# Hybrid attention and HGRN2 layer: one of the seven intra-chunk pieces moved from the Vector to the Scalar engine, with schedule steps and projection waits rearranged to suit

A Trainium2 kernel in raw Bass, reviewed for correctness before it was run.

## The reference

~~~python
import jax, jax.numpy as jnp
from jax import lax
import numpy as np
D_MODEL = 1024
BATCH = 1
SEQ = 512
DEPTH = 1
N_META = 16
ATTN_HEADS = 8
ATTN_HEAD_DIM = 64
ATTN_WIDTH = ATTN_HEADS * ATTN_HEAD_DIM
IDX_HEADS = 8
IDX_HEAD_DIM = 64
IDX_SCALE = (IDX_HEADS ** -0.5) * (IDX_HEAD_DIM ** -0.5)
ATTN_SCALE = ATTN_HEAD_DIM ** -0.5
TOPK_MAX = 256
Q_BLOCK = 128
HGRN_HEADS = 4
HGRN_KEY_DIM = 128
HGRN_VAL_DIM = 128
HGRN_WIDTH = HGRN_HEADS * HGRN_VAL_DIM
CHUNK = 64
MIX_WIDTH = ATTN_WIDTH + HGRN_WIDTH
IN_WIDTH = 4 * ATTN_WIDTH + IDX_HEADS * IDX_HEAD_DIM + IDX_HEAD_DIM + IDX_HEADS + 4 * HGRN_WIDTH
ROPE_THETA = 500000.0
ROPE_FRACTION = 4
EPS = 1e-6
kernel_name = "hymba_dsa_hgrn2_hybrid"
def rms_norm(x, g):
    xf = x.astype(jnp.float32)
    y = xf * lax.rsqrt(jnp.mean(xf * xf, axis=-1, keepdims=True) + EPS)
    return (y * g.astype(jnp.float32)).astype(x.dtype)
def layer_norm(x, g, b):
    xf = x.astype(jnp.float32)
    mu = jnp.mean(xf, axis=-1, keepdims=True)
    var = jnp.mean((xf - mu) ** 2, axis=-1, keepdims=True)
    y = (xf - mu) * lax.rsqrt(var + EPS)
    return (y * g.astype(jnp.float32) + b.astype(jnp.float32)).astype(x.dtype)
def rope_tables(T, head_dim):
    r = head_dim // ROPE_FRACTION
    half = r // 2
    inv = ROPE_THETA ** (-jnp.arange(half, dtype=jnp.float32) * 2.0 / r)
    ang = jnp.arange(T, dtype=jnp.float32)[:, None] * inv[None, :]
    return jnp.cos(ang)[:, None, :], jnp.sin(ang)[:, None, :]
def partial_rope(x, cos, sin):
    d = x.shape[-1]
    r = d // ROPE_FRACTION
    half = r // 2
    x1 = x[..., :half].astype(jnp.float32)
    x2 = x[..., half:r].astype(jnp.float32)
    rot = jnp.concatenate([x1 * cos - x2 * sin, x2 * cos + x1 * sin], axis=-1)
    return jnp.concatenate([rot.astype(x.dtype), x[..., r:]], axis=-1)
def split_columns(proj):
    sizes = [ATTN_WIDTH] * 4 + [IDX_HEADS * IDX_HEAD_DIM, IDX_HEAD_DIM, IDX_HEADS] + [HGRN_WIDTH] * 4
    points = np.cumsum(sizes)[:-1].tolist()
    return jnp.split(proj, points, axis=-1)
def sparse_attention(aq, ak, av, iq, ik, iw, idx_k_g, idx_k_b):
    B, T, _ = aq.shape
    S = T - N_META
    cos, sin = rope_tables(T, ATTN_HEAD_DIM)
    q = partial_rope(aq.reshape(B, T, ATTN_HEADS, ATTN_HEAD_DIM), cos, sin)
    k = partial_rope(ak.reshape(B, T, ATTN_HEADS, ATTN_HEAD_DIM), cos, sin)
    v = av.reshape(B, T, ATTN_HEADS, ATTN_HEAD_DIM)
    icos, isin = rope_tables(T, IDX_HEAD_DIM)
    qi = partial_rope(iq.reshape(B, T, IDX_HEADS, IDX_HEAD_DIM), icos, isin)
    ki = partial_rope(layer_norm(ik, idx_k_g, idx_k_b)[:, :, None, :], icos, isin)[:, :, 0, :]
    q_m, k_m, v_m = q[:, :N_META], k[:, :N_META], v[:, :N_META]
    s_m = jnp.einsum('bqhd,bkhd->bhqk', q_m, k_m).astype(jnp.float32) * ATTN_SCALE
    meta_causal = jnp.tril(jnp.ones((N_META, N_META), dtype=bool))
    s_m = jnp.where(meta_causal[None, None], s_m, -jnp.inf)
    p_m = jax.nn.softmax(s_m, axis=-1).astype(v.dtype)
    o_m = jnp.einsum('bhqk,bkhd->bqhd', p_m, v_m)
    q_r, k_r, v_r = q[:, N_META:], k[:, N_META:], v[:, N_META:]
    qi_r, ki_r, iw_r = qi[:, N_META:], ki[:, N_META:], iw[:, N_META:]
    n_blocks = S // Q_BLOCK
    topk = min(TOPK_MAX, S // 4)
    key_pos = jnp.arange(S)
    def to_blocks(a):
        return jnp.moveaxis(a.reshape((B, n_blocks, Q_BLOCK) + a.shape[2:]), 1, 0)
    def block_fn(args):
        blk, qb, qib, wb = args
        r = blk * Q_BLOCK + jnp.arange(Q_BLOCK)
        rel = jax.nn.relu(jnp.einsum('bqhd,bsd->bqhs', qib, ki_r))
        score = jnp.einsum('bqhs,bqh->bqs', rel, wb).astype(jnp.float32) * IDX_SCALE
        admissible = key_pos[None, :] <= r[:, None]
        score = jnp.where(admissible[None], score, -jnp.inf)
        _, sel = lax.top_k(score, topk)
        valid = sel <= r[None, :, None]
        k_sel = jax.vmap(lambda kb, ib: kb[ib])(k_r, sel)
        v_sel = jax.vmap(lambda vb, ib: vb[ib])(v_r, sel)
        s_sel = jnp.einsum('bqhd,bqkhd->bhqk', qb, k_sel).astype(jnp.float32) * ATTN_SCALE
        s_sel = jnp.where(valid[:, None], s_sel, -jnp.inf)
        s_meta = jnp.einsum('bqhd,bmhd->bhqm', qb, k_m).astype(jnp.float32) * ATTN_SCALE
        p = jax.nn.softmax(jnp.concatenate([s_meta, s_sel], axis=-1), axis=-1).astype(v.dtype)
        return (jnp.einsum('bhqm,bmhd->bqhd', p[..., :N_META], v_m)
                + jnp.einsum('bhqk,bqkhd->bqhd', p[..., N_META:], v_sel))
    o_r = lax.map(block_fn, (jnp.arange(n_blocks), to_blocks(q_r), to_blocks(qi_r), to_blocks(iw_r)))
    o_r = jnp.moveaxis(o_r, 0, 1).reshape(B, S, ATTN_HEADS, ATTN_HEAD_DIM)
    return jnp.concatenate([o_m, o_r], axis=1).reshape(B, T, ATTN_WIDTH)
def hgrn2(hq, hf, hi, lower_bound):
    B, T, _ = hq.shape
    f32 = jnp.float32
    q = jax.nn.silu(hq.astype(f32)).reshape(B, T, HGRN_HEADS, HGRN_KEY_DIM)
    f = lower_bound + (1.0 - lower_bound) * jax.nn.sigmoid(hf.astype(f32))
    log_f = jnp.log(f).reshape(B, T, HGRN_HEADS, HGRN_KEY_DIM)
    k = (1.0 - f).reshape(B, T, HGRN_HEADS, HGRN_KEY_DIM)
    v = hi.astype(f32).reshape(B, T, HGRN_HEADS, HGRN_VAL_DIM)
    pad = (-N_META) % CHUNK
    padw = ((0, 0), (pad, 0), (0, 0), (0, 0))
    q, log_f, k, v = [jnp.pad(a, padw) for a in (q, log_f, k, v)]
    Tp = T + pad
    n_chunks = Tp // CHUNK
    def chunks(a):
        return a.reshape(B, n_chunks, CHUNK, HGRN_HEADS, a.shape[-1]).transpose(1, 0, 3, 2, 4)
    causal = jnp.tril(jnp.ones((CHUNK, CHUNK), dtype=bool))[None, None, :, :, None]
    def step(state, xs):
        qc, kc, vc, gc = xs
        b = jnp.cumsum(gc, axis=2)
        diff = b[:, :, :, None, :] - b[:, :, None, :, :]
        decay = jnp.exp(jnp.where(causal, diff, -jnp.inf))
        a = jnp.einsum('bhtd,bhsd,bhtsd->bhts', qc, kc, decay)
        o = jnp.einsum('bhts,bhsv->bhtv', a, vc) + jnp.einsum('bhtd,bhdv->bhtv', qc * jnp.exp(b), state)
        b_last = b[:, :, -1]
        state = (jnp.exp(b_last)[..., None] * state
                 + jnp.einsum('bhsd,bhsv->bhdv', kc * jnp.exp(b_last[:, :, None, :] - b), vc))
        return state, o
    s0 = jnp.zeros((B, HGRN_HEADS, HGRN_KEY_DIM, HGRN_VAL_DIM), f32)
    _, o = lax.scan(step, s0, (chunks(q), chunks(k), chunks(v), chunks(log_f)))
    o = o.transpose(1, 0, 3, 2, 4).reshape(B, Tp, HGRN_HEADS, HGRN_VAL_DIM)
    return o[:, pad:].astype(hq.dtype)
def hybrid_mixer(h, w_in, idx_k_g, idx_k_b, attn_norm_g, lower_bound, hgrn_norm_g, w_out):
    B, T, _ = h.shape
    proj = jnp.einsum('btd,de->bte', h, w_in)
    aq, ak, av, ag, iq, ik, iw, hq, hf, hi, hg = split_columns(proj)
    o_attn = sparse_attention(aq, ak, av, iq, ik, iw, idx_k_g, idx_k_b)
    o_attn = rms_norm(o_attn, attn_norm_g) * jax.nn.silu(ag)
    o_hgrn = rms_norm(hgrn2(hq, hf, hi, lower_bound), hgrn_norm_g).reshape(B, T, HGRN_WIDTH)
    o_hgrn = o_hgrn * jax.nn.silu(hg)
    mixed = jnp.concatenate([o_attn, o_hgrn], axis=-1)
    return jnp.einsum('bte,ed->btd', mixed, w_out)
def setup_inputs(seed: int = 0) -> dict:
    key = jax.random.key(seed)
    ks = jax.random.split(key, 12)
    f32 = jnp.float32
    return {
        "x": jax.random.normal(ks[0], (BATCH, SEQ, D_MODEL), f32),
        "meta_tokens": jax.random.normal(ks[1], (N_META, D_MODEL), f32),
        "mix_norm": 1.0 + 0.05 * jax.random.normal(ks[2], (DEPTH, D_MODEL), f32),
        "w_in": jax.random.normal(ks[3], (DEPTH, D_MODEL, IN_WIDTH), f32) * D_MODEL ** -0.5,
        "idx_k_norm_g": 1.0 + 0.05 * jax.random.normal(ks[4], (DEPTH, IDX_HEAD_DIM), f32),
        "idx_k_norm_b": 0.02 * jax.random.normal(ks[5], (DEPTH, IDX_HEAD_DIM), f32),
        "attn_out_norm": 1.0 + 0.05 * jax.random.normal(ks[6], (DEPTH, ATTN_WIDTH), f32),
        "hgrn_lb_logits": 0.5 * jax.random.normal(ks[7], (DEPTH + 1, HGRN_WIDTH), f32),
        "hgrn_out_norm": 1.0 + 0.05 * jax.random.normal(ks[8], (DEPTH, HGRN_VAL_DIM), f32),
        "w_out": jax.random.normal(ks[9], (DEPTH, MIX_WIDTH, D_MODEL), f32) * MIX_WIDTH ** -0.5,
        "final_norm": 1.0 + 0.05 * jax.random.normal(ks[10], (D_MODEL,), f32),
    }
def reference(x, meta_tokens, mix_norm, w_in, idx_k_norm_g, idx_k_norm_b, attn_out_norm,
              hgrn_lb_logits, hgrn_out_norm, w_out, final_norm):
    B = x.shape[0]
    meta = jnp.broadcast_to(meta_tokens.astype(x.dtype)[None], (B, N_META, D_MODEL))
    h = jnp.concatenate([meta, x], axis=1)
    lower_bounds = jnp.cumsum(jax.nn.softmax(hgrn_lb_logits.astype(jnp.float32), axis=0), axis=0)
    for l in range(DEPTH):
        h = h + hybrid_mixer(rms_norm(h, mix_norm[l]), w_in[l], idx_k_norm_g[l], idx_k_norm_b[l],
                             attn_out_norm[l], lower_bounds[l], hgrn_out_norm[l], w_out[l])
    y = rms_norm(h, final_norm)
    return y[:, N_META:]
_drawn_inputs = setup_inputs
def setup_inputs(seed=0):
    import zlib
    import numpy as np
    out = dict(_drawn_inputs(seed))
    spreads = {}
    factors = {'attn_out_norm': 3.068, 'hgrn_lb_logits': 2.737, 'hgrn_out_norm': 2.949}
    for name, (base, spread) in spreads.items():
        noise = np.random.default_rng([zlib.crc32(name.encode()), seed]).standard_normal(out[name].shape)
        drawn = base * np.exp(spread * noise) if base else spread * noise
        out[name] = __import__('jax').numpy.asarray(drawn.astype(out[name].dtype))
    for name, factor in factors.items():
        out[name] = (out[name] * factor).astype(out[name].dtype)
    return out
~~~

## The kernel before

This version passed the check below.

Parts that the change does not touch are left out, as marked.

~~~python
from contextlib import ExitStack
import numpy as np
import concourse.bass as bass
from concourse import mybir
ACT = mybir.ActivationFunctionType
ALU = mybir.AluOpType
AX = mybir.AxisListType
F32 = mybir.dt.float32
F32R = mybir.dt.float32r
U8 = mybir.dt.uint8
P = 128
SEQ, D, NMETA = 512, 1024, 16
HEADS, HD = 8, 64
AW = HEADS * HD
GH, GK = 4, 128
TILES = SEQ // P
META = TILES
KC = D // P
QUARTERS = 4
KQ = KC // QUARTERS
TOPK = min(256, SEQ // 4)
RAW, RING, PROBS = 3, 6, 4
LEVELS = 7
TOP_OPS = 9
LAG = 5
INF_LEVEL = LEVELS
EPS = 1e-6
ATTN_SCALE = HD ** -0.5
IDX_SCALE = (8 ** -0.5) * (64 ** -0.5)
NEG = -1.0e30
TAKEN = -3.0e38
IKW = 72
GROUPS = {
# ... lines 34 to 46 left out
ORDER = list(GROUPS)
def row_chunk(g, k):
    return (k + KC // 2) % KC if g in ("o0", "o1") else k
def level_tables():
# ... lines 51 to 65 left out
    pieces = [s == t] + [level == l for l in (4, 3, 2, 1, 0)]
    kept = np.stack(pieces, 1).astype(np.float32)
    return sums, after, kept
PIECES = 7
BLOCKS = [(0, 64, 64, 128), (0, 32, 32, 64), (64, 96, 96, 128)]
def rope_tables():
    half = HD // 4 // 2
    inv = np.float32(500000.0) ** (-np.arange(half, dtype=np.float32) * np.float32(2.0) / np.float32(2 * half))
    pos = np.zeros((P, TILES + 1), np.float32)
    for t in range(TILES):
# ... lines 76 to 80 left out
def schedule():
    s = []
    def proj(g, i):
        s.append(("proj", g, GROUPS[g][2][i]))
    def weights(g, *qs):
        s.extend(("weights", g, q) for q in qs)
    def group(g, between=None):
        units = GROUPS[g][2]
        nxt = ORDER[ORDER.index(g) + 1] if g != ORDER[-1] else None
        between, last = between or {}, len(s)
        for i in range(len(units)):
            if nxt:
                weights(nxt, *[q for q in range(2) if i == max(0, min(q + 1, len(units) - 2))])
            if i == len(units) - 1 and nxt:
                n = len(s) - last
                s.insert(last + (n * 2 // 3 if i else n), ("weights", nxt, 2))
                s.append(("weights", nxt, 3))
            proj(g, i)
            last = len(s)
            s.extend(between.get(i, []))
    def gates(t, hp, levels):
        return [("gate", t, hp, l) for l in levels]
    def turn(t, hp):
        last = (t, hp) == (TILES - 1, 1)
        nt, nhp = (t, 1) if hp == 0 else (t + 1, 0)
        out = [("piece", t, hp, 0)]
        if hp == 1 and not last:
            out += [("kT", nt)]
        out += [("piece", t, hp, 1), ("piece", t, hp, 2)]
        if hp == 0 and t:
            out += [("state", t - 1)]
        out += gates(t, hp, [3, 2, 1, 0, INF_LEVEL])
        if last:
            return out + [("piece", t, hp, j) for j in range(3, PIECES)] + [("out", t), ("mixH", t)]
        if hp == 1:
            out += [("suffix", t)]
        out += [("decay", nt, nhp, 1)]
        for j in range(3, PIECES):
            out += [("piece", t, hp, j)]
            if j < PIECES - 1:
                out += gates(nt, nhp, [LEVELS + 2 - j])
        out += [("decay", nt, nhp, 0)]
        if hp == 0 and t:
            out += [("mixH", t - 1)]
        if hp == 1:
            out += [("out", t)]
        return out
    def index(b):
        return [("index", b, h) for h in range(8)]
    def attend(first, last):
        out = []
        for n in range(first, last):
            b, h = divmod(n, HEADS)
            if b < TILES:
                out.append(("probT", b, h))
            ahead, ah = divmod(n + 3, HEADS)
            if ahead < TILES:
                if ah == 0:
                    out.append(("meta", ahead))
                out.append(("score", ahead, ah))
                if ah == HEADS - 1:
                    out.append(("pmeta", ahead))
            if n:
                pb, ph = divmod(n - 1, HEADS)
                if pb < TILES:
                    out.append(("pv", pb, ph))
                if ph == HEADS - 3:
                    out.append(("metaT", pb))
                if ph == HEADS - 1:
                    out.append(("attn", pb))
                if ph == 1 and pb:
                    out.append(("mixA", pb - 1))
                if ph == 2 and pb:
                    out.append(("mixT", pb - 1, 0))
        return out
    rounds = [(kind, r, b) for r in range(TOPK // 8) for kind in ("find", "take") for b in range(1, TILES)]
    def top(n, steps=()):
        out, steps, n = [], list(steps), min(n, len(rounds))
        for i in range(n):
            out.append(rounds.pop(0))
            out += steps[len(steps) * i // n:len(steps) * (i + 1) // n]
        return out + (steps if n == 0 else [])
    s += [("norm", 0), ("hT", 0, 0)]
    weights("hf", 0)
    s += [("hT", 0, 1), ("norm", 1)]
    weights("hf", 1, 2)
    s += [("hT", 1, 0), ("hT", 1, 1), ("norm", 2)]
    weights("hf", 3)
    s += [("floor", 0)]
    group("hf", {0: [("hT", 2, 0), ("hT", 2, 1), ("norm", 3), ("floor", 1)],
                 1: [("hT", 3, 0), ("hT", 3, 1), ("norm", META), ("gate f", 0)],
                 2: [("gate f", 1), ("hT", META, 0), ("hT", META, 1)], 3: [("gate f", 2), ("gate f", 3)],
                 4: [("gate f", META)]})
    group("ikw", {0: [("ikT",)]})
    logs = [("log", t) for t in GROUPS["hf"][2]]
    group("iq", {0: [logs[0], ("kiT",), ("ropeT", "iq", 1)],
                 1: [logs[1], ("ropeT", "iq", 2)] + index(1),
                 2: [logs[2], ("ropeT", "iq", 3)] + index(2)[0:4]})
    T = TOP_OPS
    group("hi", {0: [logs[3]] + index(2)[4:], 1: [logs[4]] + index(3)[0:4], 2: index(3)[4:], 3: top(T), 4: top(T)})
    group("hq", {0: top(T, [("suffix", META), ("kT", 0)]), 1: top(T, [("state", META)]),
                 2: top(T, [("decay", 0, 0, 1), ("decay", 0, 0, 0)]),
                 3: top(T, gates(0, 0, [6, 5, 4]))})
    group("hg", {0: turn(0, 0), 1: turn(0, 1), 2: turn(1, 0), 3: turn(1, 1)})
    group("ag", {0: turn(2, 0), 1: turn(2, 1), 2: turn(3, 0), 3: turn(3, 1)})
    group("ak", {0: top(T) + [("ropeT", "ak", META)], 1: top(T) + [("ropeT", "ak", 0)],
                 2: top(T) + [("ropeT", "ak", 1)], 3: top(T) + [("ropeT", "ak", 2)], 4: top(96)})
    group("aq", {0: [("biases",), ("ropeT", "ak", 3)], 1: [("ropeT", "aq", 0)], 2: [("ropeT", "aq", 1)], 3: [("ropeT", "aq", 2)]})
    group("av", {0: [("ropeT", "aq", 3), ("meta", 0), ("score", 0, 0), ("score", 0, 1), ("score", 0, 2)],
# ... lines 190 to 195 left out
SCHEDULE = schedule()
FILL = {"meta": 4, "kiT": 8, "ropeT": 2, "out": 2, "decay": 0.5, "state": 1, "index": 1, "score": 1,
        "probT": 1, "pv": 1, "metaT": 1, "attn": 1, "mixT": 1, "ikT": 1, "suffix": 1,
        "pieces": (0.6, 0.6, 1.2, 1, 1, 1.3, 1.3)}
def fill_before(step, part):
    if step[0] == "piece":
        return FILL["pieces"][step[3]]
    return FILL.get(step[0], 0)
def tensor_order():
    order, between = [], []
    for step in SCHEDULE:
        if step[0] == "proj":
            _, g, t = step
            needs = {}
            for i, (s, _) in enumerate(between):
                if s[0] == "hT" and (s[1] == t or g in ("hq", "ikw")) or g in ("o0", "o1") and s == ("mixT", t, 1):
                    needs[0] = i + 1
                if g in ("o0", "o1") and s == ("mixT", t, 0):
                    needs[KC // 2] = min(i + 1 + LAG, len(between))
            first = needs.get(0, 0)
            order += between[:first]
            between = between[first:]
            want = np.cumsum([fill_before(*s) for s in between])
            done = 0
            for k in range(KC):
                while k and done < needs.get(k, 0) - first:
                    order.append(between[done])
# ... lines 223 to 234 left out
TENSOR_ORDER = tensor_order()
# ... lines 236 to 242 left out
class Banks:
# ... lines 244 to 257 left out
    def wait_freed(self, eng, key):
        eng.wait_ge(self.free[self.bank[key]], self.turn[key] + 1)
    def freed(self, key):
        return self.free[self.bank[key]]
def units():
    return [s[1:] for s in SCHEDULE if s[0] == "proj"]
def hymba_layer(nc, x, meta_tokens, mix_norm, w_in, idx_g, idx_b, attn_g, lb_logits, hgrn_g, w_out,
                final_g, t_ident, t_cos, t_sin, t_sums, t_after, t_kept, t_causal, out):
    with ExitStack() as ctx:
        def sb(name, shape, dt=F32, where=ctx):
            return where.enter_context(nc.sbuf_tensor(name, shape, dt))
        def sem(name):
            return ctx.enter_context(nc.semaphore(name))
# ... lines 271 to 316 left out
        with ExitStack() as r2:
# ... lines 318 to 322 left out
            E = sb("E", [P, LEVELS + 1, 2, P], where=r2)
            q_inf = sb("q_inf", [P, GH, P], where=r2)
            A = sb("A", [P, GH, P], where=r2)
            S = sb("S", [P, GH, GK], where=r2)
            hkT = sb("hkT", [P, GH, P], where=r2)
            k_end = sb("k_end", [P, 512], where=r2)
        with ExitStack() as r2:
            kT = sb("kT", [P, 4, SEQ], where=r2)
            kmT = sb("kmT", [P, 4, 2 * NMETA], where=r2)
            V = sb("V", [P, TILES, 512], where=r2)
# ... lines 333 to 346 left out
        bank = [ctx.enter_context(nc.psum_tensor(f"bank{i}", [P, 512], F32)) for i in range(8)]
# ... lines 348 to 467 left out
        def _(sp):
            def load_x(t):
                r = rows_of(t)
                n = norms.n[t]
                if n >= 3:
                    tr.wait_full(sp, ("hT", norms.keys[n - 3], 1))
                src = meta_tokens if t == META else x[0, t * P:(t + 1) * P, :]
                sp.dma_start(x_t[0:r, n % 3, :], src).then_inc(s_xin[t], 16)
            def load_w(n):
                g, q = quarters.keys[n]
# ... lines 478 to 505 left out
            for n in range(5, len(quarters.keys)):
                load_w(n)
                if quarters.keys[n] == ("o0", 0):
                    pj.wait_freed(sp, ("av", META))
                    sp.wait_ge(s_vzero, 2)
                    for h in range(HEADS):
                        sp.dma_start(V_meta[h * NMETA:(h + 1) * NMETA, h * HD:(h + 1) * HD],
                                     v_row[:, h * HD:(h + 1) * HD]).then_inc(s_vm, 16)
                    sp.dma_start(fb[:], final_g.rearrange("(o c) -> o c", o=1).broadcast_to([P, D])).then_inc(s_fb, 16)
                if quarters.keys[n] == ("hg", 1):
                    sp.wait_ge(s_acc, rels.at((3, 7)))
                    sp.dma_start(gain_a[:], attn_g[0:1, :].broadcast_to([P, 512])).then_inc(s_gains, 16)
                    sp.dma_start(gain_h[:], hgrn_g[0:1, :].broadcast_to([P, GK])).then_inc(s_gains, 16)
                if quarters.keys[n] == ("ikw", 3):
                    tr.wait_full(sp, ("hT", META, 1))
                    sp.dma_start(idx_gb[:, 0, :], idx_g[0:1, :].broadcast_to([P, 64])).then_inc(s_idxg, 16)
                    sp.dma_start(idx_gb[:, 1, :], idx_b[0:1, :].broadcast_to([P, 64])).then_inc(s_idxg, 16)
                if quarters.keys[n] == ("o0", 3):
                    sp.wait_ge(s_mixH, 4)
# ... lines 525 to 531 left out
        def _(pool):
            steps = [0]
            def link(ins):
                steps[0] += 1
                ins.then_inc(s_p, 1)
                pool.wait_ge(s_p, steps[0])
            def rstd(dst, src, scale, done, r=P, eps=EPS):
                link(pool.tensor_scalar(dst, src, scale, eps, ALU.mult, ALU.add))
                pool.tensor_tensor(dst, dst, mhalf[0:r, 0:dst.shape[1]], ALU.pow).then_inc(done, 1)
            link(pool.memset(mhalf, -0.5))
            pool.memset(A[:, :, :], 0.0).then_inc(s_azero, 1)
            for step in SCHEDULE:
# ... lines 544 to 579 left out
                elif kind == "proj" and step[1:] == ("ak", META):
                    sd.wait_full(pool, ("decay", 3, 1, 0, 1))
                    pool.memset(kmT[:, :, :], 0.0).then_inc(s_vzero, 1)
                    tr.wait_full(pool, ("kT", 3))
                    pool.wait_ge(s_X, gates.at((3, 1, INF_LEVEL)))
                    pool.wait_ge(s_kend, suffixes.at(2))
# ... lines 586 to 595 left out
        def _(act):
            steps = [0]
            def link(ins):
                steps[0] += 1
                ins.then_inc(s_a, 1)
                act.wait_ge(s_a, steps[0])
            act.dma_start(gb[:], mix_norm[0:1, :].broadcast_to([P, D])).then_inc(s_gb, 16)
            act.dma_start(ident[:], t_ident).then_inc(s_ident, 16)
            def weights_hi(g, q):
# ... lines 605 to 610 left out
            def unit(g, t):
# ... lines 612 to 616 left out
                if g in ("hf", "hq", "hg", "ag"):
                    wait_temp(act, u)
                    pj.wait_full(act, u)
                    ins = act.activation(temp_of(u), src[0:r, :], ACT.Tanh, scale=0.5)
                    ins.then_inc(pj.freed(u) if g == "hf" else s_tanh, 1)
                elif g == "hi":
                    pj.wait_full(act, u)
                    act.activation(hv[0:r, t, :], src[0:r, :], ACT.Copy).then_inc(pj.freed(u), 1)
                elif g == "av":
                    pj.wait_full(act, u)
                    act.wait_ge(s_mixH, 4)
                    dst = v_row[:, :] if t == META else V[:, t, :]
                    act.activation(dst, src[0:r, :], ACT.Copy).then_inc(pj.freed(u), 1)
                elif g == "ikw":
                    pj.wait_full(act, u)
                    act.activation(ikT[0:IKW, :], src[0:IKW, :], ACT.Copy).then_inc(pj.freed(u), 1)
                else:
                    n = ropes.n[u]
                    if n >= 2:
                        tr.wait_full(act, ("ropeT",) + ropes.keys[n - 2])
                    pj.wait_full(act, u)
                    act.activation(rows[0:r, n % 2, :], src[0:r, :], ACT.Copy).then_inc(pj.freed(u), 1)
            for step in SCHEDULE:
                kind = step[0]
# ... lines 641 to 651 left out
                elif kind == "hT":
# ... lines 653 to 656 left out
                    act.activation(hT_hi[:, 4 * half:4 * half + 4, cols_of(t)],
                                   b[:, :].rearrange("p (k t) -> p k t", k=4)[:, :, 0:r], ACT.Copy).then_inc(s_hhi, 1)
                elif kind == "weights":
                    weights_hi(*step[1:])
                elif kind == "proj":
                    unit(*step[1:])
                elif kind == "log":
                    t = step[1]
                    r = rows_of(t)
                    if hfs.n[t] == 0:
                        act.wait_ge(s_staged, 48)
                        act.activation(sums[:, :, :].rearrange("p l t -> p (l t)"), staged[:, 0:1024], ACT.Copy)
                        act.activation(after[:], staged[:, 1024:1152], ACT.Copy)
                    act.wait_ge(s_fk, hfs.at(t))
                    link(act.activation(f_of(t), f_of(t), ACT.Ln))
                    act.activation(g_hi[0:r, t, :], f_of(t), ACT.Copy).then_inc(s_ghi, 1)
                elif kind == "ikT":
                    tr.wait_full(act, step)
                    act.activation(ik_row[:, :, :], bank[tr.bank[step]][:, 0:TILES * IKW]
                                   .rearrange("p (t c) -> p t c", t=TILES), ACT.Copy).then_inc(tr.freed(step), 1)
                elif kind == "kiT":
                    tr.wait_full(act, step)
                    act.activation(kiT[:, :], bank[tr.bank[step]][:, :], ACT.Copy).then_inc(tr.freed(step), 1)
                elif kind == "ropeT":
                    _, g, t = step
                    b4 = bank[tr.bank[step]][:, :].rearrange("p (j t) -> p j t", j=4)
                    tr.wait_full(act, step)
                    if g == "iq":
                        ins = act.activation(qiT[:, :, (t - 1) * P:t * P], b4, ACT.Copy)
                    elif g == "aq":
                        ins = act.activation(qT[:, :, t * P:(t + 1) * P], b4, ACT.Copy)
                    elif t == META:
                        act.wait_ge(s_vzero, 2)
                        act.activation(kmT[0:HD, :, 0:NMETA], b4[0:HD, :, 0:NMETA], ACT.Copy)
                        ins = act.activation(kmT[HD:P, :, NMETA:2 * NMETA], b4[HD:P, :, 0:NMETA], ACT.Copy)
                    else:
                        ins = act.activation(kT[:, :, t * P:(t + 1) * P], b4, ACT.Copy)
                    ins.then_inc(tr.freed(step), 1)
                elif kind == "index":
                    _, b, h = step
# ... lines 697 to 699 left out
                    sd.wait_full(act, step)
                    w = (b + 1) * P
                    act.activation(rel[:, n % 2, 0:w], bank[sd.bank[step]][:, 0:w], ACT.Relu)\
                        .then_inc(sd.freed(step), 1)
                elif kind == "kT":
                    t = step[1]
                    tr.wait_full(act, step)
                    if kTs.n[t]:
                        mi.wait_full(act, ("piece", t - 1, 1, 0))
                        act.wait_ge(s_X, gates.at((t - 1, 1, INF_LEVEL)))
                    act.activation(hkT[:, :, :], bank[tr.bank[step]][:, :].rearrange("p (h t) -> p h t", h=GH),
                                   ACT.Copy).then_inc(tr.freed(step), 1)
                elif kind == "decay":
                    _, t, hp, half = step
                    n = pairs.n[(t, hp)]
                    if n:
                        mi.wait_full(act, ("piece",) + pairs.keys[n - 1] + (2 if half else PIECES - 1,))
                        act.wait_ge(s_X, gates.at(pairs.keys[n - 1] + (INF_LEVEL,)))
                    for i in range(2):
                        key = step + (i,)
                        sd.wait_full(act, key)
                        act.activation(E[:, 4 * half:4 * half + 4, i, :],
                                       bank[sd.bank[key]][:, :].rearrange("p (l t) -> p l t", l=4), ACT.Exp)\
                            .then_inc(sd.freed(key), 1)
                elif kind == "suffix":
                    t = step[1]
                    r = rows_of(t)
                    mi.wait_full(act, step)
                    if suffixes.n[t]:
                        mi.wait_full(act, ("state", suffixes.keys[suffixes.n[t] - 1]))
                    act.activation(k_end[0:r, :], bank[6][0:r, :], ACT.Exp).then_inc(mi.freed(step), 1)
                elif kind == "out":
                    t = step[1]
                    mi.wait_full(act, step)
                    if outs.n[t]:
                        act.wait_ge(s_mixH, mixHs.at(outs.keys[outs.n[t] - 1]))
                    act.activation(o_row[:, :], bank[7][:, :], ACT.Copy, scale=0.5).then_inc(mi.freed(step), 1)
                    mi.wait_freed(act, step)
                    for h in range(GH):
                        link(act.activation(junk[:, :], o_row[:, h * GK:(h + 1) * GK], ACT.Square,
                                            accum_out=ms_h[:, h:h + 1])) if h < GH - 1 else \
                            act.activation(junk[:, :], o_row[:, h * GK:(h + 1) * GK], ACT.Square,
                                           accum_out=ms_h[:, h:h + 1]).then_inc(s_osq, 1)
                elif kind == "meta":
                    b = step[1]
                    mi.wait_full(act, step)
                    if b >= 2:
                        tr.wait_full(act, ("metaT", b - 2))
                    else:
                        act.wait_ge(s_mixH, 4)
                    act.activation(pm[:, b % 2, :], bank[6][:, 0:P], ACT.Copy).then_inc(mi.freed(step), 1)
                elif kind == "pmeta":
                    act.wait_ge(s_pmsub, pmetas.at(step[1]))
                    half = pm[:, step[1] % 2, :]
                    act.activation(half, half, ACT.Exp, scale=ATTN_SCALE).then_inc(s_pmexp, 1)
                elif kind == "score":
                    _, b, h = step
# ... lines 757 to 760 left out
                elif kind == "probT":
# ... lines 762 to 765 left out
                    if n >= 2:
                        act.wait_ge(s_pv, n - 1)
                    act.activation(probT[:, n % 2, 0:w], bank[tr.bank[step]][:, 0:w], ACT.Copy)\
                        .then_inc(tr.freed(step), 1)
                elif kind == "metaT":
                    tr.wait_full(act, step)
                    if step[1]:
                        mi.wait_full(act, ("attn", step[1] - 1))
                    act.activation(pmT[:, :], bank[tr.bank[step]][:, 0:P], ACT.Copy).then_inc(tr.freed(step), 1)
                elif kind == "attn":
                    mi.wait_freed(act, step)
# ... lines 777 to 791 left out
        def _(dve):
# ... lines 793 to 806 left out
            def silu(u, dst):
                z = temp_of(u)
                dve.wait_ge(s_tanh, silus.at(u))
                dve.scalar_tensor_tensor(out=dst, in0=z, scalar=1.0, in1=bank[pj.bank[u]][:, :], op0=ALU.add,
                                         op1=ALU.mult).then_inc(pj.freed(u), 1)
            last_round = {}
            for step in SCHEDULE:
# ... lines 814 to 835 left out
                elif kind == "hT" or kind == "mixT":
# ... lines 837 to 843 left out
                    dve.tensor_tensor(hT_lo[at], bank[tr.bank[step]][:, :].rearrange("p (k t) -> p k t", k=4)[:, :, 0:r],
                                      hT_hi[at].bitcast(F32), ALU.subtract).then_inc(tr.freed(step), 1)
                elif kind == "weights" and step[1:] in lo_dve.n:
                    g, q = step[1:]
# ... lines 848 to 855 left out
                elif kind == "proj":
# ... lines 857 to 875 left out
                    elif g in ("o0", "o1"):
# ... lines 877 to 880 left out
                        yt = y[:, t, half * 512:(half + 1) * 512]
                        dve.tensor_tensor(yt, yt, bank[pj.bank[u]][:, :], ALU.add).then_inc(pj.freed(u), 1)
                elif kind == "gate f":
                    t = step[1]
# ... lines 885 to 934 left out
                elif kind == "find":
                    b = step[2]
                    dve.wait_ge(s_v, last_round[b])
                    last_round[b] = mark(dve.max(top8[:, b, :], bias[b][:, :]))
                elif kind == "take":
                    b = step[2]
# ... lines 941 to 943 left out
                    for b in range(1, TILES):
                        dve.wait_ge(s_v, last_round[b])
                        last_round[b] = mark(dve.tensor_scalar(bias[b][:, :], bias[b][:, :], 0.5 * TAKEN, NEG,
                                                               ALU.is_gt, ALU.mult))
                elif kind == "gate":
                    _, t, hp, l = step
                    for i in range(2):
                        sd.wait_freed(dve, ("decay", t, hp, int(l >= 4), i))
                    tr.wait_freed(dve, ("kT", t))
                    pair = slice(2 * hp, 2 * hp + 2)
                    keys, queries = hkT[:, pair, :], hqT[:, pair, t * P:(t + 1) * P]
                    if l == INF_LEVEL:
                        if hp == 0 and t:
                            mi.wait_full(dve, ("out", t - 1))
                        dve.tensor_copy(decay_end[:, t % 2, pair], E[:, INF_LEVEL, :, P - 1])
                        dve.tensor_tensor(q_inf[:, pair, :], E[:, INF_LEVEL, :, :], queries, ALU.mult).then_inc(s_X, 1)
                    else:
                        def halves(ap):
                            return ap.rearrange("p h (b two m) -> p h b two m", two=2, m=1 << l)
                        e = halves(E[:, l, :, :])
                        for side, z in ((0, keys), (1, queries)):
                            ins = dve.tensor_tensor(e[:, :, :, side, :], e[:, :, :, side, :],
                                                    halves(z)[:, :, :, side, :], ALU.mult)
                        ins.then_inc(s_X, 1)
                elif kind == "piece":
                    _, t, hp, j = step
                    pair = slice(2 * hp, 2 * hp + 2)
                    if (t, hp, j) == (0, 0, 0):
                        dve.wait_ge(s_azero, 1)
                        dve.wait_ge(s_kept, 1)
                    if j == 0 and hp == 0 and t:
                        mi.wait_full(dve, ("out", t - 1))
                    src = bank[mi.bank[step]][:, 0:2 * P].rearrange("p (h t) -> p h t", h=2)
                    mi.wait_full(dve, step)
                    if j:
                        mi.wait_freed(dve, ("piece", t, hp, j - 1))
                    if j == 1:
                        for s0, s1, t0, t1 in BLOCKS:
                            ins = dve.tensor_copy(A[s0:s1, pair, t0:t1], src[s0:s1, :, t0:t1])
                    else:
                        ins = dve.copy_predicated(A[:, pair, :], kept[:, max(j - 1, 0):max(j, 1), :].broadcast_to([P, 2, P]), src)
                    ins.then_inc(mi.freed(step), 1)
                elif kind == "suffix":
                    t = step[1]
                    r = rows_of(t)
                    mi.wait_freed(dve, step)
                    dve.tensor_tensor(k_end[0:r, :], k_end[0:r, :], hk[0:r, t, :], ALU.mult).then_inc(s_kend, 1)
                elif kind == "state":
                    t = step[1]
                    mi.wait_full(dve, step)
                    if t == META:
                        dve.tensor_copy(S[:, :, :], bank[6][:, :].rearrange("p (h v) -> p h v", h=GH))\
                            .then_inc(mi.freed(step), 1)
                    else:
                        mi.wait_full(dve, ("out", t))
                        for h in range(GH):
                            ins = dve.scalar_tensor_tensor(out=S[:, h, :], in0=S[:, h, :],
                                                           scalar=decay_end[:, t % 2, h:h + 1],
                                                           in1=bank[6][:, h * GK:(h + 1) * GK],
                                                           op0=ALU.mult, op1=ALU.add)
                        ins.then_inc(mi.freed(step), 1)
                elif kind == "mixH":
                    t = step[1]
                    dve.wait_ge(s_ors, mixHs.at(t))
                    o4 = o_row[:, :].rearrange("p (h v) -> p h v", h=GH)
                    link(dve.tensor_tensor(o4, o4, over_heads(rs_h, GH, GK), ALU.mult))
# ... lines 1010 to 1012 left out
                elif kind == "meta":
                    b = step[1]
                    mi.wait_freed(dve, step)
                    link(dve.tensor_reduce(mmax[b % 2], pm[:, b % 2, :].rearrange("p (h m) -> p h m", h=HEADS), AX.X, ALU.max))
                elif kind == "score":
                    _, b, h = step
# ... lines 1019 to 1022 left out
                    dve.tensor_tensor_reduce(prob[:, h % PROBS, 0:w], bank[sd.bank[step]][:, 0:w], bias[b][:, :], 1.0,
                                             mmax[b % 2][:, h:h + 1], ALU.add, ALU.max, pmax[b % 2][:, h:h + 1])\
                        .then_inc(sd.freed(step), 1)
                    sd.wait_freed(dve, step)
                    dve.tensor_scalar(nmax[b % 2][:, h:h + 1], pmax[b % 2][:, h:h + 1], -ATTN_SCALE, None, ALU.mult)\
                        .then_inc(s_nmax, 1)
                elif kind == "pmeta":
                    half = step[1] % 2
                    pm3 = pm[:, half, :].rearrange("p (h m) -> p h m", h=HEADS)
                    dve.tensor_tensor(pm3, pm3, over_heads(pmax[half], HEADS, NMETA), ALU.subtract).then_inc(s_pmsub, 1)
                elif kind == "metaT":
                    b = step[1]
# ... lines 1035 to 1039 left out
                elif kind == "attn":
                    b = step[1]
                    mi.wait_full(dve, step)
                    dve.tensor_tensor(attn_row.rearrange("p (h d) -> p h d", h=HEADS),
                                      bank[7][:, :].rearrange("p (h d) -> p h d", h=HEADS), over_heads(prec), ALU.mult)\
                        .then_inc(mi.freed(step), 1)
                elif kind == "mixA":
                    b = step[1]
# ... lines 1048 to 1056 left out
                                             op0=ALU.mult, op1=ALU.mult).then_inc(s_fin, 1)
        @block.tensor
        def _(pe):
            pe.wait_ge(s_ident, 16)
            ready = set()
            def transposes(step, sources, width=P):
                b = bank[tr.bank[step]]
                tr.wait_free(pe, step)
                for i, src in enumerate(sources):
                    r, c = src.shape
                    ins = pe.transpose(b[0:c, width * i:width * i + r], src, ident[0:r, 0:r])
                ins.then_inc(full["tr"], 1)
            def project(u, k):
                g, t = u
                r = P if g == "hq" else rows_of(t)
                width = GROUPS[g][1]
                n0 = quarters.n[(g, 0)]
                cols = slice(0, SEQ) if g in ("hq", "ikw") else cols_of(t)
                b = bank[pj.bank[u]]
                if k == 0:
                    if g in ("o0", "o1"):
                        tr.wait_freed(pe, ("mixT", t, 1))
                    else:
                        for tt in ([0, 1, 2, 3] if g in ("hq", "ikw") else [t]):
                            for half in range(2):
                                tr.wait_freed(pe, ("hT", tt, half))
                    pj.wait_free(pe, u)
                last_unit = u[1] == GROUPS[g][2][-1]
                if k == KC // 2 and g in ("o0", "o1"):
                    tr.wait_freed(pe, ("mixT", t, 0))
                q, j = divmod(k, KQ)
                slot = (n0 + q) % RING
                if (g, q) not in ready:
                    wait_lo(pe, (g, q))
                    ready.add((g, q))
                row = row_chunk(g, k)
                h_hi, h_lo = hT_hi[:, row, cols], hT_lo[:, row, cols]
                m_hi, m_lo = w_hi[:, slot, j, 0:width], w_lo[:, slot, j, 0:width]
                if g == "hq":
                    c = slice(t * P, (t + 1) * P)
                    pairs = [(m_hi[:, c], h_hi), (m_hi[:, c], h_lo), (m_lo[:, c], h_hi)]
                elif g == "ikw":
                    pairs = [(m_hi, h_hi), (m_hi, h_lo), (m_lo, h_hi)]
                else:
                    pairs = [(h_hi, m_hi), (h_hi, m_lo), (h_lo, m_hi)]
                dst = b[0:IKW, :] if g == "ikw" else b[0:r, 0:512]
                for i, (a, m) in enumerate(pairs):
                    ins = pe.matmul(dst, a, m, start=(k == 0 and i == 0), stop=(k == KC - 1 and i == 2))
                if k == KC - 1:
                    ins.then_inc(full["pj"], 1)
                elif last_unit and j == KQ - 1:
                    ins.then_inc(s_wused, 1)
            for step, part in TENSOR_ORDER:
                kind = step[0]
                if kind == "hT":
                    _, t, half = step
                    r = rows_of(t)
                    pe.wait_ge(s_xn, norms.at(t))
                    transposes(step, [x_t[0:r, norms.n[t] % 3, k * P:(k + 1) * P] for k in range(4 * half, 4 * half + 4)])
                elif kind == "proj":
                    project(step[1:], part)
                elif kind == "ikT":
                    pj.wait_freed(pe, ("ikw", 0))
                    transposes(step, [ikT[0:IKW, t * P:(t + 1) * P] for t in range(TILES)], IKW)
                elif kind == "kiT":
                    pe.wait_ge(s_iktwo, 1)
                    transposes(step, [ik_two[:, t, :, :].rearrange("p two d -> p (two d)") for t in range(TILES)])
                elif kind == "ropeT":
# ... lines 1125 to 1127 left out
                    transposes(step, [rows[0:r, ropes.n[(g, t)] % 2, j * P:(j + 1) * P] for j in range(4)])
                elif kind == "kT":
                    t = step[1]
                    pe.wait_ge(s_fk, hfs.at(t))
                    transposes(step, [hk[:, t, j * P:(j + 1) * P] for j in range(4)])
                elif kind == "index":
# ... lines 1134 to 1136 left out
                    tr.wait_freed(pe, ("kiT",))
                    lanes = slice(64 * (h % 2), 64 * (h % 2) + 64)
                    w = (b + 1) * P
                    pe.matmul(bank[sd.bank[step]][:, 0:w], qiT[lanes, h // 2, (b - 1) * P:b * P], kiT[lanes, 0:w],
# ... lines 1141 to 1170 left out
                elif kind == "piece":
# ... lines 1172 to 1174 left out
                    if j == 0:
                        tr.wait_freed(pe, ("kT", t))
                        for h in (2 * hp, 2 * hp + 1):
                            pj.wait_freed(pe, ("hq", h))
                    else:
                        pe.wait_ge(s_X, gates.at((t, hp, 5 if j == 1 else 6 - j)))
# ... lines 1181 to 1194 left out
                elif kind == "out":
                    t = step[1]
                    pe.wait_ge(s_X, gates.at((t, 1, INF_LEVEL)))
                    mi.wait_freed(pe, ("piece", t, 1, PIECES - 1))
                    prev = states.keys[outs.n[t]]
                    mi.wait_freed(pe, ("state", prev))
# ... lines 1201 to 1258 left out
def program(nc, arrays, out_shape):
    aps = []
    for name, a in arrays.items():
        aps.append(nc.dram_tensor(name, a.shape, mybir.dt.from_np(a.dtype), kind="ExternalInput").ap())
    aps.append(nc.dram_tensor("out_0_dram", out_shape, F32, kind="ExternalOutput").ap())
    hymba_layer(nc, *aps)
_INS = ["x", "meta_tokens", "mix_norm", "w_in", "idx_k_norm_g", "idx_k_norm_b", "attn_out_norm",
# ... lines 1266 to 1280 left out
~~~

## The change

The change relieves the Vector engine in the HGRN2 turns by letting the Scalar engine copy the off-diagonal blocks of piece 1 from PSUM into `A`. The key transpose for the next tile moves behind the gates and the suffix, so that the Scalar engine reaches its piece copy first. At the start, the first weight quarter is converted before the first transposed activations. Each projection starts once the first half of its transposed rows is ready, and waits for the second half only at `k == KC // 2`.

~~~diff
--- before.py
+++ after.py
@@ -103,18 +103,16 @@
     def turn(t, hp):
         last = (t, hp) == (TILES - 1, 1)
         nt, nhp = (t, 1) if hp == 0 else (t + 1, 0)
         out = [("piece", t, hp, 0)]
-        if hp == 1 and not last:
-            out += [("kT", nt)]
         out += [("piece", t, hp, 1), ("piece", t, hp, 2)]
         if hp == 0 and t:
             out += [("state", t - 1)]
         out += gates(t, hp, [3, 2, 1, 0, INF_LEVEL])
         if last:
             return out + [("piece", t, hp, j) for j in range(3, PIECES)] + [("out", t), ("mixH", t)]
         if hp == 1:
-            out += [("suffix", t)]
+            out += [("suffix", t), ("kT", nt)]
         out += [("decay", nt, nhp, 1)]
         for j in range(3, PIECES):
             out += [("piece", t, hp, j)]
             if j < PIECES - 1:
@@ -159,11 +157,12 @@
         for i in range(n):
             out.append(rounds.pop(0))
             out += steps[len(steps) * i // n:len(steps) * (i + 1) // n]
         return out + (steps if n == 0 else [])
-    s += [("norm", 0), ("hT", 0, 0)]
+    s += [("norm", 0)]
     weights("hf", 0)
-    s += [("hT", 0, 1), ("norm", 1)]
+    s += [("hT", 0, 0), ("hT", 0, 1)]
+    s += [("norm", 1)]
     weights("hf", 1, 2)
     s += [("hT", 1, 0), ("hT", 1, 1), ("norm", 2)]
     weights("hf", 3)
     s += [("floor", 0)]
@@ -720,8 +719,17 @@
                         sd.wait_full(act, key)
                         act.activation(E[:, 4 * half:4 * half + 4, i, :],
                                        bank[sd.bank[key]][:, :].rearrange("p (l t) -> p l t", l=4), ACT.Exp)\
                             .then_inc(sd.freed(key), 1)
+                elif kind == "piece" and step[3] == 1:
+                    _, t, hp, j = step
+                    pair = slice(2 * hp, 2 * hp + 2)
+                    src = bank[mi.bank[step]][:, 0:2 * P].rearrange("p (h t) -> p h t", h=2)
+                    mi.wait_full(act, step)
+                    mi.wait_freed(act, ("piece", t, hp, 0))
+                    for s0, s1, t0, t1 in BLOCKS:
+                        ins = act.activation(A[s0:s1, pair, t0:t1], src[s0:s1, :, t0:t1], ACT.Copy)
+                    ins.then_inc(mi.freed(step), 1)
                 elif kind == "suffix":
                     t = step[1]
                     r = rows_of(t)
                     mi.wait_full(act, step)
@@ -964,9 +972,9 @@
                         for side, z in ((0, keys), (1, queries)):
                             ins = dve.tensor_tensor(e[:, :, :, side, :], e[:, :, :, side, :],
                                                     halves(z)[:, :, :, side, :], ALU.mult)
                         ins.then_inc(s_X, 1)
-                elif kind == "piece":
+                elif kind == "piece" and step[3] != 1:
                     _, t, hp, j = step
                     pair = slice(2 * hp, 2 * hp + 2)
                     if (t, hp, j) == (0, 0, 0):
                         dve.wait_ge(s_azero, 1)
@@ -976,14 +984,10 @@
                     src = bank[mi.bank[step]][:, 0:2 * P].rearrange("p (h t) -> p h t", h=2)
                     mi.wait_full(dve, step)
                     if j:
                         mi.wait_freed(dve, ("piece", t, hp, j - 1))
-                    if j == 1:
-                        for s0, s1, t0, t1 in BLOCKS:
-                            ins = dve.tensor_copy(A[s0:s1, pair, t0:t1], src[s0:s1, :, t0:t1])
-                    else:
-                        ins = dve.copy_predicated(A[:, pair, :], kept[:, max(j - 1, 0):max(j, 1), :].broadcast_to([P, 2, P]), src)
-                    ins.then_inc(mi.freed(step), 1)
+                    dve.copy_predicated(A[:, pair, :], kept[:, max(j - 1, 0):max(j, 1), :].broadcast_to([P, 2, P]),
+                                        src).then_inc(mi.freed(step), 1)
                 elif kind == "suffix":
                     t = step[1]
                     r = rows_of(t)
                     mi.wait_freed(dve, step)
@@ -1077,14 +1081,16 @@
                     if g in ("o0", "o1"):
                         tr.wait_freed(pe, ("mixT", t, 1))
                     else:
                         for tt in ([0, 1, 2, 3] if g in ("hq", "ikw") else [t]):
-                            for half in range(2):
-                                tr.wait_freed(pe, ("hT", tt, half))
+                            tr.wait_freed(pe, ("hT", tt, 0))
                     pj.wait_free(pe, u)
                 last_unit = u[1] == GROUPS[g][2][-1]
                 if k == KC // 2 and g in ("o0", "o1"):
                     tr.wait_freed(pe, ("mixT", t, 0))
+                elif k == KC // 2:
+                    for tt in ([0, 1, 2, 3] if g in ("hq", "ikw") else [t]):
+                        tr.wait_freed(pe, ("hT", tt, 1))
                 q, j = divmod(k, KQ)
                 slot = (n0 + q) % RING
                 if (g, q) not in ready:
                     wait_lo(pe, (g, q))
~~~

## The check

The check is the build for the chip, then a run in the instruction-level simulator with its race detector on. The run must end, and the outputs must be finite and agree with the reference within bounds. The ways it can end:

A. it passes
B. a data race: two accesses to the same memory (SBUF, PSUM or DRAM) that nothing orders, a PSUM bank conflict among them
C. a semaphore race: a wait that different increments can meet, or an increment or clear that is not ordered with a wait and can change what the wait sees
D. deadlock or hang: instructions wait on each other for ever, whether the build finds the cycle, the simulator stops, or the run times out
E. NaN or inf turns up in an output or on the way
F. wrong values: finite, but they differ from the reference by more than the check allows
G. a read of memory that was never written or still holds another tile's data, or an access out of bounds
H. the build refuses the kernel: no space, an operand or instruction that the hardware rules do not allow, or a check of the builder such as low-precision accumulation
I. the chip stops the program with an error

## The review, before the run

**Buffer `A`.** It now has two writers besides the initial memset.
- The Vector engine writes piece 0 with `copy_predicated` and increments `mi.freed` for it. The Scalar engine waits with `mi.wait_freed(act, ("piece", t, hp, 0))`, writes its three blocks, and puts the increment on the last.
- The Vector engine's piece 2 still runs `mi.wait_freed(dve, ("piece", t, hp, j - 1))` with j = 2, so it follows the Scalar write.
- The zeroing of `A` (`s_azero`) and the previous tile's read of `A` (`mi.wait_full(dve, ("out", t - 1))`) are awaited on the Vector engine. Both precede piece 0, so they reach the Scalar engine through its freed count.
- `out` on TensorE waits for piece 6 to be freed, which is later than pieces 1 and 2 on the same chain.

Carrying the increment only on the last of several ACTIVATEs is already done for `kmT`.

**PSUM banks and `free` semaphores.** Each piece still gives exactly one freed increment: piece 1 from the Scalar engine, the other six from the Vector engine. TensorE refills a bank only after the previous turn is freed, so increments from different engines on one semaphore stay ordered. The Scalar engine waits `mi.wait_full(act, step)` before it reads. The relative order of `mi` steps is unchanged, as is that of `tr` steps.

**Deadlock, the place that deserves the least trust.**
- The `kT` branch on the Scalar engine waits for `gates.at((t - 1, 1, INF_LEVEL))`. The Vector engine reaches that gate only after piece 2, which now needs the Scalar engine's piece 1. At its old place `kT` would close a cycle.
- The new order on the Scalar engine is piece 1, suffix, `kT(nt)`, `decay(nt, 0, 1)`, so the gate can be reached first.
- The first consumers of `kT(nt)` are the gates of level 6, 5, 4 for `nt` (after piece 3) and piece 0 of the next turn. Both come later in the schedule. The last turn has neither suffix nor `kT`.
- TensorE's piece 1 needs gate level 5, which ran in the previous turn (in the `hq` group for the first).
- The ring wait also holds. `weights(nxt, 2)` needs slot n−6, freed by part k = 1 of the group's last unit. In a 19-step hp = 0 turn it is inserted at index 12, after piece 1 on the Scalar engine. TensorE issues k = 1 early in that turn, with no dependence on a later Scalar step. The hp = 0 turn kept its length.

**`hkT` reuse.** The Scalar engine still waits for piece `(t-1, 1, 0)` full and for the INF gate, which covers TensorE and Vector readers.

**Memory reused after the turns.** The Pool waits on `kT 3`, the last decay, `s_X` and `s_kend` keep their meaning. `s_X` at `(3, 1, INF_LEVEL)` still implies that piece 1 is done, because piece 2 on the Vector engine waits for it. `V` still waits for `s_mixH` 4.

**Projection halves.** `row_chunk` returns k for every group except `o0` and `o1`. Half 0 writes rows 0–3 and half 1 writes rows 4–7, so waiting for half 1 at k = 4 precedes the first read of row 4. The `hq` and `ikw` groups wait for all four tiles at both points. The `elif` leaves the `mixT` waits alone. The early `s_wused` at k = 1 guards only weight slots.

**Start.** `weights("hf", 0)` now precedes `hT(0, 0)` on the Scalar engine. It needs the first weight load. The shown x-reload waits are on TensorE transposes: tile 3 needs `hT(0, 1)`. The initial Sync lines are not shown, so this rests on the first weight load coming before any such wait.

**Operands and numerics.** The blocks start at partitions 0, 0 and 64, with 64, 32 and 32 partitions. Source and destination partitions match, and both sides are fp32. A Scalar Copy from PSUM into SBUF is used throughout. The regions read are those the Vector copy read, so no new unwritten bytes are touched.

Chances: A 0.89, B 0.03, C 0.015, D 0.04, E 0.005, F 0.005, G 0.005, H 0.01, I 0.

Forecast: A

## The result

The version passed the check.

## An earlier try

An earlier version of this change deadlocked:

~~~text
DeadlockException: Deadlock detected!
simulate(): machine quiescent with 14 timeline(s) still parked — deadlock:
  core 0 I-126: parked on SemWait { wait: SyncWait { sync_type: semaphore, id: 119, ant_name: Some("s_wlo_pool"), wait_mode: sem_ge_imm, wait_value: Some(19), wait_reg: None }, receive_overhead_ns: 0 }
  core 0 I-1657: parked on SemWait { wait: SyncWait { sync_type: semaphore, id: 197, ant_name: Some("mi_free7"), wait_mode: sem_ge_imm, wait_value: Some(4), wait_reg: None }, receive_overhead_ns: 7 }
  core 0 I-1660: parked on DeviceAcquire { device: Engine { engine: DVE, component: WAIT_STAGE }, role: OTHER, parts: DeviceParts { mask: 65535, mode: 0 } }
  core 0 I-272: parked on SemWait { wait: SyncWait { sync_type: semaphore, id: 157, ant_name: Some("s_osq"), wait_mode: sem_ge_imm, wait_value: Some(1), wait_reg: None }, receive_overhead_ns: 35 }
  core 0 I-274: parked on DeviceAcquire { device: Engine { engine: Pool, component: WAIT_STAGE }, role: OTHER, parts: DeviceParts { mask: 65535, mode: 0 } }
  core 0 I-276: parked on DeviceAcquire { device: Engine { engine: Pool, component: WAIT_STAGE }, role: OTHER, parts: DeviceParts { mask: 65535, mode: 0 } }
[cut]
~~~

From that version to this one:

~~~diff
--- before.py
+++ after.py
@@ -98,28 +98,26 @@
             proj(g, i)
             last = len(s)
             s.extend(between.get(i, []))
     def gates(t, hp, levels):
         return [("gate", t, hp, l) for l in levels]
     def turn(t, hp):
         last = (t, hp) == (TILES - 1, 1)
         nt, nhp = (t, 1) if hp == 0 else (t + 1, 0)
         out = [("piece", t, hp, 0)]
-        if hp == 1 and not last:
-            out += [("kT", nt)]
         out += [("piece", t, hp, 1), ("piece", t, hp, 2)]
         if hp == 0 and t:
             out += [("state", t - 1)]
         out += gates(t, hp, [3, 2, 1, 0, INF_LEVEL])
         if last:
             return out + [("piece", t, hp, j) for j in range(3, PIECES)] + [("out", t), ("mixH", t)]
         if hp == 1:
-            out += [("suffix", t)]
+            out += [("suffix", t), ("kT", nt)]
         out += [("decay", nt, nhp, 1)]
         for j in range(3, PIECES):
             out += [("piece", t, hp, j)]
             if j < PIECES - 1:
                 out += gates(nt, nhp, [LEVELS + 2 - j])
         out += [("decay", nt, nhp, 0)]
         if hp == 0 and t:
             out += [("mixH", t - 1)]
         if hp == 1:
@@ -157,21 +155,20 @@
     def top(n, steps=()):
         out, steps, n = [], list(steps), min(n, len(rounds))
         for i in range(n):
             out.append(rounds.pop(0))
             out += steps[len(steps) * i // n:len(steps) * (i + 1) // n]
         return out + (steps if n == 0 else [])
     s += [("norm", 0)]
     weights("hf", 0)
     s += [("hT", 0, 0), ("hT", 0, 1)]
-    weights("hf", 1)
     s += [("norm", 1)]
-    weights("hf", 2)
+    weights("hf", 1, 2)
     s += [("hT", 1, 0), ("hT", 1, 1), ("norm", 2)]
     weights("hf", 3)
     s += [("floor", 0)]
     group("hf", {0: [("hT", 2, 0), ("hT", 2, 1), ("norm", 3), ("floor", 1)],
                  1: [("hT", 3, 0), ("hT", 3, 1), ("norm", META), ("gate f", 0)],
                  2: [("gate f", 1), ("hT", META, 0), ("hT", META, 1)], 3: [("gate f", 2), ("gate f", 3)],
                  4: [("gate f", META)]})
     group("ikw", {0: [("ikT",)]})
     logs = [("log", t) for t in GROUPS["hf"][2]]
~~~

## Which parts matter

Each of these was run through the same check:

- the change without its part at lines 163 to 724 (from `s += [("norm", 0), ("hT", 0, 0)]`) of the kernel before: deadlocked ("DeadlockException: Deadlock detected! / simulate(): machine quiescent with 7 timeline(s) still parked — deadlock: /   core 0 I-124: parked on SemWait { wait: SyncWait { sync_type: semaphore, id: 119, ant_name: Some("s_wlo_pool"), wait_mode: sem_ge_imm, wait_value: Some(18), wait_reg: None }, receive_overhead_ns: 0 }")
- the change without its part at lines 980 to 985 (from `if j == 1:`) of the kernel before: passed the check
- the change without its part at lines 1081 to 1087 (from `for half in range(2):`) of the kernel before: passed the check

## Why

**Order on the Scalar engine.** This is the riskiest place, and the earlier try bears on it. The two versions differ in the position of `("kT", nt)` and in one `weights("hf", 1)` step.

In the earlier version, a turn with `hp == 1`, the last one aside, ran piece 0, `kT(nt)`, piece 1, piece 2, then the gates. In code order on the Scalar engine, `kT(nt)` came first. It waited at `act.wait_ge(s_X, gates.at((t - 1, 1, INF_LEVEL)))`, where that step's `t` is `nt`, so the gate belongs to the current turn. Its copy of piece 1 came after.

On the Vector engine piece 2 comes before that gate. Piece 2 waits at `mi.wait_freed(dve, ("piece", t, hp, j - 1))` for the freed count of piece 1, which only the Scalar engine now gives. So the Scalar engine waits for the gate, the Vector engine waits for piece 1, and neither moves. Turn (0, 1) is the first with such a step.

The report fits. An instruction is parked on `mi_free7` at 4, another is held at the DVE wait stage, and a third is parked on `s_osq` at 1. The first `out` step, which gives that `s_osq` count, stands at the end of turn (0, 1). The stall is therefore past the start of the program, which points to `kT` and away from the moved weights step. The weights step alone was not run. Naming the `mi_free7` wait as piece 1 of turn (0, 1) would need the bank assignment, which is left out.

In the passing version `out += [("suffix", t), ("kT", nt)]` stands after the gates. The Scalar engine has then finished piece 1 before it waits for the gate. The first users of `hkT` for `nt`, the level 6 gate after piece 3 and piece 0 of the next turn, come later still.

**Who gives piece 1's freed count.** Exactly one engine must. The Vector branch now reads `step[3] != 1`, and the Scalar branch adds `ins.then_inc(mi.freed(step), 1)`. The run without lines 163 to 724 loses the Scalar branch, while the narrowed Vector condition lies outside that range. On that reading nobody frees piece 1, and piece 2 waits for ever. The run did deadlock, with a wait on `s_wlo_pool` at 18. It also restored the old order of the first steps, and no run separates the two.

The run that kept the `if j == 1:` body in the Vector branch passed. With the narrowed condition that body cannot be reached, so removing it is only tidying.

**Writes to `A`.** The Vector writes of pieces 0 and 2 name `A[:, pair, :]`, masked by `kept`, and that range takes in the blocks that the Scalar engine writes for piece 1. `mi.wait_freed(act, ("piece", t, hp, 0))` orders piece 1 after piece 0, and the Vector wait with j = 2 orders piece 2 after piece 1. The Scalar engine needs no wait of its own for the memset or for the previous `out`, because the Vector engine waits for both no later than the tile's first piece 0. Without the Scalar wait nothing shown orders the Scalar engine's piece 1 writes to `A` after the Vector engine's piece 0; this was not run.

**Split projection waits.** `row_chunk` returns `k` outside `o0` and `o1`. Half 1 writes rows 4 to 7 and is awaited at `k == KC // 2`, which is 4, before row 4 is read. The run with the old double wait also passed, so the split is not needed for correctness. A wait placed after k = 4 would have let a matmul read unordered rows; this was not run.

## On a chip

The pass does not show whether one increment on the last of three ACTIVATEs also covers the two earlier writes to `A` on silicon. The Trainium skill's page "PSUM — Partial Sum Buffer" calls the Scalar queue strict FIFO and says that an update attached to an engine instruction fires on that instruction's completion, but nothing shown measures this sequence, and no chip run is shown.

## The review in hindsight

The review was right, and one step decided it: "At its old place `kT` would close a cycle." It traced the INF gate back through piece 2 to piece 1 and checked the new Scalar order against that chain. The earlier try deadlocked with `kT` at the old place, as that step says it would. Ranking deadlock as the least trusted place was also right, since both failing runs shown are deadlocks.

The statement that each piece still gives exactly one freed increment fits the failing run without the Scalar branch, and the argument from `row_chunk` about rows 4 to 7 held. The start order was left resting on Sync lines that are not printed; the review said so, and the pass supports it.

## What to carry to other kernels

When a step moves from one engine to another, walk the new engine's program order and look for an earlier step there that waits on something the old engine does only after the moved step. Here that was `kT`, waiting for a gate behind piece 2, and the earlier try, with `kT` ahead of piece 1, deadlocked. Check also that exactly one engine still gives each completion count, since a step that both engines skip leaves its waiters parked.
